# A change to a kernel

A Trainium2 kernel in raw Bass. Each change is traced through the code before it is run; then its result is given, and at the end why.

## The inputs

From the reference program:

~~~python
D_MODEL = 1024
BATCH = 1
SEQ = 256
DEPTH = 2
NSA_HEADS = 8
NSA_HEAD_DIM = 64
NSA_KV_HEADS = 2
NSA_GROUP = NSA_HEADS // NSA_KV_HEADS
NSA_WIDTH = NSA_HEADS * NSA_HEAD_DIM
KV_WIDTH = NSA_KV_HEADS * NSA_HEAD_DIM
CMP_LEN = 32
CMP_STRIDE = 16
CMP_HIDDEN = 256
SLC_LEN = 64
SLC_TOPN = 16
WINDOW = 512
Q_BLOCK = 128
RET_HEADS = 4
RET_HEAD_DIM = 128
RET_WIDTH = RET_HEADS * RET_HEAD_DIM
RET_CHUNK = 128
MEM_LEN = 256
MEM_HEADS = 4
MEM_HEAD_DIM = D_MODEL // MEM_HEADS
D_FF = 2816
EPS = 1e-6
NEG = -1e30
IN_SIZES = (NSA_WIDTH,
            KV_WIDTH, KV_WIDTH,
            KV_WIDTH, KV_WIDTH,
            KV_WIDTH, KV_WIDTH,
            NSA_HEADS * 3,
            RET_WIDTH, RET_WIDTH, RET_WIDTH, RET_WIDTH)
IN_WIDTH = sum(IN_SIZES)
IN_OFFSETS = tuple(int(o) for o in np.cumsum(IN_SIZES)[:-1])
CHUNK = 64
POOL_WIDTH = D_MODEL // 2
POOL_WINDOWS = (2, 4, 8, 16)
N_POOL_GROUPS = len(POOL_WINDOWS)
POOL_GROUP = POOL_WIDTH // N_POOL_GROUPS
HEAD_DIM = 64
def setup_inputs(seed=0):
    out = dict(first_inputs(seed))
    for name, value in second_inputs(seed + 1).items():
        if name != "x":
            out[name + "_2"] = value
    return out
def setup_inputs(seed=0):
    import zlib
    import numpy as np
    out = dict(_drawn_inputs(seed))
    spreads = {}
    factors = {'ffn1_post_g': 2.892,
     'ret_gn_g': 3.911,
     'xa_pre_g': 2.73,
     'ffn2_pre_g': 3.61,
     'ffn2_post_g': 4.885,
     'g_pre_mix_2': 3.092,
     'pool_scale_2': 5.69,
     'g_post_mix_2': 4.824,
     'g_pre_ffn_2': 4.545,
     'g_post_ffn_2': 5.03}
    for name, (base, spread) in spreads.items():
        noise = np.random.default_rng([zlib.crc32(name.encode()), seed]).standard_normal(out[name].shape)
        drawn = base * np.exp(spread * noise) if base else spread * noise
        out[name] = __import__('jax').numpy.asarray(drawn.astype(out[name].dtype))
    for name, factor in factors.items():
        out[name] = (out[name] * factor).astype(out[name].dtype)
    return out
~~~

## The kernel

This version passes the check below. Parts that the changes do not touch are left out, as marked.

~~~python
from contextlib import ExitStack
import numpy as np
import concourse.bass as bass
from concourse import mybir
F32 = mybir.dt.float32
F32R = mybir.dt.float32r
I32 = mybir.dt.int32
ALU = mybir.AluOpType
ACT = mybir.ActivationFunctionType
AX = mybir.AxisListType
T = 256
DM = 1024
# ... lines 13 to 42 left out
    def at(self, *name):
        return self.sem, self.value[name] if self.counted else self.step
# ... lines 45 to 49 left out
    def wait_ge(self, sem, value):
        if self.met.get(sem.name, 0) < value:
            self.met[sem.name] = value
            self.e.wait_ge(sem, value)
# ... lines 54 to 59 left out
def constants():
# ... lines 61 to 77 left out
    half = np.arange(8)
# ... lines 79 to 186 left out
    place, before = [], []
# ... lines 188 to 200 left out
def build(nc, A, out):
    ctx = ExitStack()
    with ctx:
        def sb(name, n, dt=F32):
            return ctx.enter_context(nc.sbuf_tensor(name, [128, n], dt))
        def sem(name):
            return ctx.enter_context(nc.semaphore(name))
        RAW = sb("raw", NRAW * 2048)
        WHI = sb("whi", NSPLIT * 2048, F32R)
        WLO = sb("wlo", NSPLIT * 2048, F32R)
# ... lines 211 to 218 stand in the diff
        HLO = sb("hlo", 2 * 512, F32R)
        CS = sb("cs", 992)
        W2C = sb("w2c", 512)
        SM = sb("sm", 400)
        R = sb("region", NREG)
        small = sb("small2", 392 + 8 + 32)
        PSC2 = sb("pc", 384)
        PS = ctx.enter_context(nc.psum_tensor("ps", [128, 8, 512], F32))
# ... lines 227 to 230 left out
        const_in = {n: Done(sem(n + "_in"), 16) for n in ("ident", "small", "masks", "pe", "ps", "w2", "pos")}
# ... lines 232 to 242 left out
        COS = small[:, 400:416]
        SIN = small[:, 416:432]
        PET = SM[:, 0:64]
        PSC = SM[:, 64:72]
# ... lines 247 to 260 left out
        posf = st[:, 264:266]
        ang = st[:, 268:284]
# ... lines 263 to 268 left out
        pe_in = R[0:64, 7168:7296]
        ps_in = R[0:8, 7296:7424]
        pos_in = R[0:2, 7424:7552].bitcast(I32)
        pos_row = R[0:2, 7552:7680]
# ... lines 273 to 278 stand in the diff
        kvT = R[:, 1024:2048]
        kvv = kvT.rearrange("p (b n) -> p b n", b=4)
        vN = R[:, 2048:2560].rearrange("p (m n) -> p m n", m=2)
# ... lines 282 to 339 left out
        number = {x[0]: i for i, x in enumerate(items)}
        place, before = home_of(items)
        homes = [(WHI[:, i * 2048:(i + 1) * 2048], WLO[:, i * 2048:(i + 1) * 2048]) for i in range(NSPLIT)]
        homes.append((MHI[:, :], MLO[:, :]))
# ... lines 344 to 351 left out
        def gain_of(s, which):
            i = gain_no[s, which] % NG
            return GV[:, i * DM:(i + 1) * DM]
# ... lines 355 to 365 stand in the diff
            return STAGES[s][0]
        FIRST = {"ffn": (("gate", 0), ("up", 0)), "relu": (("ff1", 0), ("ff1", 1)), "hybrid": (("v_r", 0), ("v_r", 1)),
                 "memory": (("wq", 0), ("wq", 1)), "sparse": (("q", 0), ("q", 1))}
        BY_K = {"ffn": False, "relu": False, "hybrid": True, "memory": False, "sparse": True}
        def first_items(s):
            return [number[s, tag, c] for tag, c in FIRST[kind_of(s)]]
        def sync(e):
            q = Queue(e)
            def load(i):
                (s, tag, c), src, k, n = items[i]
                dst = raw_of(i).rearrange("p (k n) -> p k n", k=k)
                if i >= NRAW:
                    q.wait_ge(*dve.at("lo", i - NRAW))
# ... lines 379 to 401 left out
        def gpsimd(e):
            q = Queue(e)
            def tt(o, a, b, op, *names):
                q.wait_ge(*pool.last())
                e.tensor_tensor(o, a, b, op).then_inc(*pool.did(*names))
# ... lines 407 to 433 left out
            def small_loads():
                e.dma_start(pe_in, A["cmp_pe"].rearrange("l c (k a) d -> (l c k) (a d)", a=2)).then_inc(*const_in["pe"].did(("in",)))
                e.dma_start(ps_in, A["pool_scale_2"].rearrange("l (g p) -> (l g) p", p=128)).then_inc(*const_in["ps"].did(("in",)))
                e.dma_start(W2C[:, :].rearrange("p (a d) -> p a d", d=64),
                            A["cmp_w2"].rearrange("l c (k p) d -> p (l c k) d", p=128)).then_inc(*const_in["w2"].did(("in",)))
                e.dma_start(pos_in, A["positions_2"].rearrange("o (m p) -> (o m) p", p=128)).then_inc(*const_in["pos"].did(("in",)))
# ... lines 440 to 445 left out
            def ffn(s):
                relu = kind_of(s) == "relu"
                for j in range(2 if relu else 1, 15 if relu else 10):
                    if s == 0 and j == 1:
                        small_loads()
                    if s in (0, 4) and j == 5:
                        q.wait_ge(*dve.at("hidden", s, 0))
                        q.wait_ge(*pe.at("gate", s, 5))
                        q.wait_ge(*act.at("rope",))
# ... lines 455 to 458 left out
            def hybrid(s):
                l = STAGES[s][1]
                q.wait_ge(*dve.at("hidden", s - 1, 10))
# ... lines 462 to 490 left out
            def sparse(s):
                l = STAGES[s][1]
                q.wait_ge(*dve.at("hidden", s - 1, 15 if l else 10))
# ... lines 494 to 496 left out
                def rope(v, h, *names):
# ... lines 498 to 529 left out
        def scalar(e):
            q = Queue(e)
            at = {"split": 0}
            def put(o, i, f, *names, **kw):
                q.wait_ge(*act.last())
                e.activation(o, i, f, **kw).then_inc(*act.did(*names))
            def split_to(i):
                while at["split"] <= min(i, len(items) - 1):
# ... lines 538 to 540 left out
                    raw, hi = raw_of(n), homes[place[n]][0]
                    q.wait_ge(*raw_in[n % NRAW].at("raw", n))
                    if before[n] is not None:
                        q.wait_ge(*pe.at("used", before[n]))
                    if place[n] == NSPLIT and memory_last(n) is not None:
                        q.wait_ge(*pe.at("used", memory_last(n)))
                    for h in range(2):
                        c = slice(h * k * w // 2, (h + 1) * k * w // 2)
                        put(hi[:, c], raw[:, c], ACT.Copy, ("hi", n, h))
            def take(s, tag, c, ahead=AHEAD):
                split_to(number[s, tag, c] + ahead)
            def square(o, i, ss, scale, *names):
# ... lines 553 to 559 stand in the diff
                square(SQ[:, 0:512], PS[:, 4 + 2 * m, :], ssq[:, 2 * m:2 * m + 1], scale, ("post_sq", s, m, 0))
                q.wait_ge(*dve.at("post_weigh", s, m, 1))
                square(SQ[:, 512:1024], PS[:, 5 + 2 * m, :], ssq[:, 2 * m + 1:2 * m + 2], scale, ("post_sq", s, m, 1))
            def row_square(s, m):
# ... lines 564 to 585 left out
            def ffn(s):
                relu = kind_of(s) == "relu"
                for m in range(2):
                    q.wait_ge(*pe.at("first", s, m))
                    if relu:
                        put(G[:, m, :], PS[:, m, :], ACT.Relu, ("first_g", s, m))
                    else:
                        put(G[:, m, 0:256], PS[:, m, 0:256], ACT.Tanh, ("first_g", s, m), scale=0.5)
                def first_hidden(i):
                    q.wait_ge(*pe.at("first_turned", s, i))
                    put(HH[i], PS[:, i, :], ACT.Copy, ("hidden_hi", s, i))
                for j in range(2 if relu else 1, 16 if relu else 11):
                    if relu:
                        take(s, "ff1", j)
# ... lines 600 to 615 stand in the diff
                            for n in range(2):
                                q.wait_ge(*dve.at("angle", n))
# ... lines 618 to 623 stand in the diff
                    put(HH[j % 2], H[:, j % 2, :], ACT.Copy, ("hidden_hi", s, j))
                take(s, "ff2" if relu else "down", 14 if relu else 9)
                take(s, "ff2" if relu else "down", 15 if relu else 10)
            def eight(s, tag, betweens=()):
                for n in range(2):
                    take(s, tag, n)
                    if n == 1:
                        split_to(number[s, tag, 1] + 3)
# ... lines 632 to 658 left out
            def hybrid(s):
                l = STAGES[s][1]
                for m in range(2):
                    q.wait_ge(*pe.at("first", s, m))
# ... lines 663 to 692 left out
                put(kvT[:, 0:512], PS[:, 7, :], ACT.Copy, ("slc", l))
# ... lines 694 to 700 left out
                for m in range(2):
                    put(gr[:, m * 512:(m + 1) * 512], PS[:, (3, 0)[m], :], ACT.Tanh, ("g_r", l, m), scale=0.5)
                take(s, "win", 0)
                q.wait_ge(*pe.at("win", l))
                put(kvT[:, 512:1024], PS[:, 2, :], ACT.Copy, ("win", l))
# ... lines 706 to 712 stand in the diff
                def fill(slot):
                    for x in HFILL[slot]:
                        if x == "norm":
                            q.wait_ge(*dve.at("ret_centred", l))
# ... lines 717 to 719 left out
                        elif x == "tiles":
                            for m in range(2):
                                halves(s + 0.5, m, 1, m)
                        elif x != "scale":
# ... lines 724 to 749 left out
            def memory(s):
                l = STAGES[s][1]
                def query(c, bank):
                    q.wait_ge(*pe.at("mq", l, c))
                    put(mqT[:, c * 512:(c + 1) * 512], PS[:, bank, :], ACT.Copy, ("mq", l, c))
                def scores(c):
                    o = 2 * (c % 2)
                    q.wait_ge(*dve.at("ms_max", l, c))
                    for m in range(2):
                        put(mP[:, c, m, :], PS[:, c % 2, m * 256:(m + 1) * 256], ACT.Exp, ("ms_exp", l, c, m), scale=0.0625,
                            bias=nb[:, o + m:o + m + 1], accum_out=den[:, o + m:o + m + 1])
                def turned(c):
                    q.wait_ge(*pe.at("ms_turned", l, c))
# ... lines 763 to 769 stand in the diff
                take(s, "wq", 2)
                query(0, 0)
                query(1, 1)
# ... lines 773 to 777 left out
                turned(0)
                scores(2)
                outs(0)
                turned(1)
# ... lines 782 to 790 left out
            def sparse(s):
# ... lines 792 to 803 left out
                for m in range(2):
                    q.wait_ge(*pe.at("first", s, m))
# ... lines 806 to 822 left out
                for m in range(2):
                    w = 128 * (m + 1)
                    q.wait_ge(*pe.at("index", l, m))
                    put(RL[m], PS[:, 4:8, :].rearrange("p b (a n) -> p b a n", a=2)[:, :, :, 0:w], ACT.Relu, ("index", l, m),
                        scale=0.125)
                heads(skT, 0, "skT")
                def fill(slot):
                    for x in SFILL[slot]:
                        if x == "select":
                            continue
                        if x[0] == "u":
# ... lines 834 to 836 left out
                            if c == 1:
                                q.wait_ge(*pe.at("u", l, m))
                                put(U[:, m * 512:(m + 1) * 512], PS[:, 3, :], ACT.Copy, ("u", l, m))
                        elif x[0] == "means":
                            a = x[1]
                            q.wait_ge(*dve.at("sel", l, 1))
                            q.wait_ge(*pe.at("means", l, a))
                            put(DT[:, a * 512:a * 512 + 512], PS[:, 3, :], ACT.Copy, ("means", l, a))
                        else:
# ... lines 846 to 852 stand in the diff
                    fill(2 * u)
                    q.wait_ge(*pe.at("s_turned", l, u, 0))
                    put(sPT[u % 2][:, 0:512], PS[:, 0, :], ACT.Copy, ("s_pt", l, u))
# ... lines 856 to 860 left out
                for n in range(2):
                    take(s, "w_out2", n)
                    if n == 1:
                        split_to(number[s, "w_out2", 1] + 3)
# ... lines 865 to 872 left out
        def vector(e):
            q = Queue(e)
            at = {"split": 0}
            def tt(o, a, b, op, *names):
                q.wait_ge(*dve.last())
                e.tensor_tensor(o, a, b, op).then_inc(*dve.did(*names))
# ... lines 879 to 881 left out
            def stt(o, a, s, b, op0, op1, *names):
                q.wait_ge(*dve.last())
                e.scalar_tensor_tensor(o, a, s, b, op0, op1).then_inc(*dve.did(*names))
            def cp(o, a, *names):
                q.wait_ge(*dve.last())
                e.tensor_copy(o, a).then_inc(*dve.did(*names))
# ... lines 888 to 893 left out
            def split_to(i):
                while at["split"] <= min(i, len(items) - 1):
# ... lines 896 to 898 left out
                    raw, (hi, lo) = raw_of(n), homes[place[n]]
                    for h in range(2):
                        c = slice(h * k * w // 2, (h + 1) * k * w // 2)
                        q.wait_ge(*act.at("hi", n, h))
                        tt(lo[:, c], raw[:, c], hi[:, c].bitcast(F32), ALU.subtract, *([("lo", n)] if h else []))
            def take(s, tag, c, ahead=AHEAD):
                split_to(number[s, tag, c] + ahead)
            def gain_here(s, which):
                i = gain_no[s, which]
# ... lines 908 to 914 stand in the diff
                g = gain_here(s, "post")
                q.wait_ge(*pe.at("y", s - 1, m))
                if h == 0:
# ... lines 918 to 921 left out
                tt(XN[:, tokens(m, h)], PS[:, 4 + 2 * m + h, :], g[:, h * 512:h * 512 + 512], ALU.mult, *names)
            def half_var(m, times, *names):
                ts(var[:, m:m + 1], ssq[:, 2 * m:2 * m + 1], ssq[:, 2 * m + 1:2 * m + 2], times ** -2.0 * EPS, ALU.add, ALU.add, *names)
# ... lines 925 to 969 left out
                halves(s, 1, 1, 3)
                split_to(i1 + 1)
            def small_setup():
# ... lines 973 to 983 stand in the diff
                    tt(ang.rearrange("p (m j) -> p m j", m=2), bc(posf, 8), bm(INV, 2), ALU.mult)
                    ts(nrd, ang, 1.0 / TWO_PI, shift / TWO_PI, ALU.mult, ALU.add)
                    ts(nrd, nrd, ROUND, None, ALU.add)
                    ts(nrd, nrd, ROUND, None, ALU.subtract)
                    for c in (PI_A, PI_B, PI_C):
                        stt(ang, nrd, -c, ang, ALU.mult, ALU.add)
                    ts(ang, ang, shift, None, ALU.add)
                    ts(ang, ang, 3.14159, -3.14159, ALU.min, ALU.max, ("angle", n))
            def ffn(s):
                relu = kind_of(s) == "relu"
                for m in range(2):
                    q.wait_ge(*act.at("first_g", s, m))
                    if relu:
                        tt(HN[:, m, :], G[:, m, :], PS[:, m, :], ALU.mult, ("hn", s, m))
                    else:
                        stt(G[:, 2 + m, 0:256], G[:, m, 0:256], 1.0, PS[:, m, 0:256], ALU.add, ALU.mult)
                        stt(HN[:, m, 0:256], G[:, 2 + m, 0:256], 0.5, PS[:, m, 256:512], ALU.mult, ALU.mult, ("hn", s, m))
                def first_hidden(i):
                    q.wait_ge(*act.at("hidden_hi", s, i))
                    tt(HL[i], PS[:, i, :], HH[i].bitcast(F32), ALU.subtract, ("hidden", s, i))
                def slot_free(j):
                    if j >= (4 if relu else 3):
                        q.wait_ge(*pool.at("hidden", s, j - 2))
                for j in range(2 if relu else 1, 16 if relu else 11):
                    hf = H[:, j % 2, :]
                    if relu:
                        take(s, "ff1", j)
# ... lines 1011 to 1036 stand in the diff
                take(s, "ff2" if relu else "down", 14 if relu else 9)
                take(s, "ff2" if relu else "down", 15 if relu else 10)
            def memory_piece(s, p):
                if p < 8:
                    if p % 2 == 0:
                        take(s, "wk", p // 2)
                elif (p - 8) // 2 % 2 == 0:
                    take(s, "wv", 2 * ((p - 8) // 4) + p % 2, AHEAD - p % 2)
            def maxima(name, l, u, P, w, scale):
                o = 4 * (u % 2)
                red(mx[:, o:o + 4], P[u % 2][:, :, 0:w], ALU.max)
                ts(nb[:, o:o + 4], mx[:, o:o + 4], -scale, None, ALU.mult, ALU.bypass, (name + "_max", l, u))
            def hybrid(s):
# ... lines 1050 to 1117 left out
                for m in range(2):
                    x = XN[:, m * DM:(m + 1) * DM]
                    q.wait_ge(*act.at("mem_sq", l, m))
                    ts(var[:, 0:1], ssq[:, m:m + 1], 1.0 / DM, EPS, ALU.mult, ALU.add, ("mem_var", l, m))
                    q.wait_ge(*pool.at("mem_root", l, m))
                    stt(x, x, rstd[:, m:m + 1], g, ALU.mult, ALU.mult, ("mem_n", l, m), *([("gain", gain_no[s, "mem"])] if m else []))
                for c in range(2):
                    take(s, "g_r", c)
                for m in range(2):
                    q.wait_ge(*act.at("g_r", l, m))
                    v = gr[:, m * 512:(m + 1) * 512]
                    stt(v, v, 1.0, PS[:, (3, 0)[m], :], ALU.add, ALU.mult, ("g_r", l, m))
                cmp_turn(1)
                q.wait_ge(*region_in.at("decay", l))
                q.wait_ge(*pe.at("ret_scores", l))
                tt(ST[:, 0:1024], PS[:, 4:6, :].rearrange("p b n -> p (b n)"), DEC[:, 0:1024], ALU.mult)
                tt(ST[:, 1024:1536], PS[:, 7, :], DEC[:, 1024:1536], ALU.mult, ("ret_scores", l))
                take(s, "win", 0)
# ... lines 1136 to 1142 stand in the diff
                red(rsum, PS[:, 6:8, :].rearrange("p m (h n) -> p m h n", h=4), ALU.add)
                ts(rsum, rsum, 1.0 / 128, None, ALU.mult)
                for m in range(2):
                    tt(xr[:, m, 1], PS[:, 6 + m, :].rearrange("p (h n) -> p h n", h=4), bc(rsum[:, 4 * m:4 * m + 4], 128), ALU.subtract,
                       *([("ret_centred", l)] if m else []))
                def fill(slot):
                    for x in HFILL[slot]:
                        if x == "norm":
                            q.wait_ge(*act.at("ret_square", l))
                            red(rsum, xr[:, :, 0], ALU.add)
                            ts(rvar, rsum, 4.0 / 128, 4.0 * EPS, ALU.mult, ALU.add, ("ret_var", l))
                        elif x == "scale":
                            for m in range(2):
                                q.wait_ge(*pool.at("ret_root", l))
                                tt(xr[:, m, 1], xr[:, m, 1], bc(rsum[:, 4 * m:4 * m + 4], 128), ALU.mult, ("ret_x", l, m))
# ... lines 1158 to 1206 left out
            def fin(s, l, m):
                q.wait_ge(*act.at("fin_sq", l, m))
                ts(var[:, 0:1], ssq[:, m:m + 1], 1.0 / 512, EPS, ALU.mult, ALU.add, ("fin_var", l, m))
                q.wait_ge(*pool.at("fin_root", l, m))
                stt(XN[:, m * DM:m * DM + 512], O_[:, m * 512:(m + 1) * 512], rstd[:, m:m + 1], gain_here(s, "ret")[:, 512:1024], ALU.mult,
                    ALU.mult, ("fin", l, m), *([("gain", gain_no[s, "ret"])] if m else []))
            def memory(s):
                l = STAGES[s][1]
                def scores(c):
# ... lines 1216 to 1218 left out
                    ts(nb[:, o:o + 2], mx[:, o:o + 2], -0.0625, None, ALU.mult, ALU.bypass, ("ms_max", l, c))
                    q.wait_ge(*act.at("ms_exp", l, c, 1))
                    rcp(den[:, o:o + 2], den[:, o:o + 2])
                    for m in range(2):
# ... lines 1223 to 1230 stand in the diff
                scores(1)
                scores(2)
                outs(0)
# ... lines 1234 to 1237 left out
                split_to(number[s, "wo", 1] + 3)
# ... lines 1239 to 1242 left out
            def sparse(s):
# ... lines 1244 to 1256 left out
                def select(m):
# ... lines 1258 to 1261 left out
                    for h in range(8):
                        rh = RL[m][:, h % 4, h // 4, :]
                        stt(sc, rh, iw[:, m, h:h + 1], ch if h == 0 else sc, ALU.mult, ALU.add)
# ... lines 1265 to 1271 left out
                def fill(slot):
                    for x in SFILL[slot]:
                        if x == "select":
                            select(1)
                        elif x[0] == "u" and x[1] == 0:
                            take(s, "u", x[2], AHEAD - x[2])
                        elif x[0] == "pooled":
# ... lines 1279 to 1287 stand in the diff
                    bi = PSC2[:, m * 128:m * 128 + w]
                    q.wait_ge(*pe.at("s_scores", l, u))
                    if u >= 2:
                        q.wait_ge(*pe.at("s_turned", l, u - 2, SUNITS[u - 2][0]))
                    for i in range(2):
                        sv = PS[:, b + i, :].rearrange("p (a n) -> p a n", a=2)[:, :, 0:w]
                        stt(sP[u % 2][:, 2 * i:2 * i + 2, 0:w], sv, 0.125, bm(bi, 2), ALU.mult, ALU.add, ("s_shift", l, u, i))
# ... lines 1295 to 1328 left out
        def tensor(e):
            q = Queue(e)
            def mm(o, l, r, start, stop, *names):
                m = e.matmul(o, l, r, start=start, stop=stop)
                if names:
                    m.then_inc(*pe.did(*names))
            def turned(o, i, k, *names):
                m = e.transpose(o, i, CS[0:k, 0:k])
                if names:
                    m.then_inc(*pe.did(*names))
# ... lines 1339 to 1342 left out
            def weights(i):
                q.wait_ge(*dve.at("lo", i))
                return halves_of(i)
# ... lines 1346 to 1352 left out
            def turn(s):
                it, by_k = first_items(s), BY_K[kind_of(s)]
                def product(m, part):
                    for i, n in enumerate(it):
                        hi, lo = weights(n)
# ... lines 1358 to 1373 left out
                for half in range(2):
                    q.wait_ge(*dve.at("xn", s, 0, half))
# ... lines 1376 to 1378 left out
                for half in range(2):
                    q.wait_ge(*dve.at("xn", s, 1, half))
                    blocks(s, 1, half, 2 + half)
# ... lines 1382 to 1384 left out
            def up_tile(hi, lo, f, bank, half, xh, xl, *names):
                o = PS[:, bank, half * 256:(half + 1) * 256]
                for k in range(8):
                    c = slice(f * 128, (f + 1) * 128)
                    three(o, hi[:, k, c], lo[:, k, c], xh[:, k, :], xl[:, k, :], k == 0, k == 7, *(names if k == 7 else ()))
            def up(s, tag, c, bank, *names, n=2):
                i = number[s, tag, c]
# ... lines 1392 to 1397 stand in the diff
                for n in range(2):
                    c = slice(n * 512, (n + 1) * 512)
                    three(PS[:, 4 + 2 * m + n, :], ah[:, kk, ms], al[:, kk, ms], hi[:, kk, c], lo[:, kk, c], start, stop, *(names if n else ()))
            def down(i, ah, al, first, *names):
                w = weights(i)
                for m in range(2):
                    for kk in range(2):
                        down_part(w, ah, al, m, kk, first and kk == 0, False, *((("used", i), *names) if (m, kk) == (1, 1) else ()))
            def last_downs(s, its, acts, waits, hook=None):
                for n, (i, m, kk) in enumerate(EVEN):
                    if n == 4 and hook:
                        hook()
                    w = weights(its[i])
# ... lines 1411 to 1416 left out
            def eight(s, tag, order, waits, betweens=(), hook=None):
                for n, c in enumerate(order[:2]):
                    q.wait_ge(*waits(c, 1))
                    down(number[s, tag, n], ahv[:, 2 * c:2 * c + 2, :], alv[:, 2 * c:2 * c + 2, :], n == 0)
                    if betweens:
                        betweens[n]()
                its = [number[s, tag, 2], number[s, tag, 3]]
                acts = [(ahv[:, 2 * c:2 * c + 2, :], alv[:, 2 * c:2 * c + 2, :]) for c in order[2:]]
                last_downs(s, its, acts, lambda i, m: waits(order[2 + i], m), hook)
            def turned_pair(src, bank, f0, *names):
                for f in range(2):
                    for m in range(2):
                        turned(PS[:, bank, f * 256 + m * 128:f * 256 + (m + 1) * 128], src[:, m, (f0 + f) * 128:(f0 + f + 1) * 128], 128,
# ... lines 1430 to 1443 stand in the diff
                    turned_pair(HN, i, 2 * i, ("first_turned", s, i))
                def hidden(n):
                    if n < (2 if relu else 1) or n == (15 if relu else 10):
                        return dve.at("hidden", s, n)
                    return pool.at("hidden", s, n)
# ... lines 1449 to 1478 stand in the diff
                        i = number[s, "down", n]
                    if relu or j < 10:
                        q.wait_ge(*hidden(n))
                        down(i, hhv[n % 2], hlv[n % 2], n == 0, ("down", s, n))
                tag, n = ("ff2", 14) if relu else ("down", 9)
                last_downs(s, [number[s, tag, n], number[s, tag, n + 1]], [(hhv[n % 2], hlv[n % 2]), (hhv[(n + 1) % 2], hlv[(n + 1) % 2])],
                           lambda i, m: hidden(n + i))
            def natural(s, tag, banks, w, *names):
                for c in range(2):
                    i = number[s, tag, c]
                    hi, lo = weights(i)
# ... lines 1490 to 1495 left out
            def memory_piece(s, p):
                l = STAGES[s][1]
                if p < 8:
                    c, f = p // 2, p % 2
                    i = number[s, "wk", c]
                    hi, lo = weights(i)
# ... lines 1502 to 1507 left out
                hi, lo = weights(i)
# ... lines 1509 to 1515 left out
            def hybrid(s):
# ... lines 1517 to 1599 left out
                for m in range(2):
                    q.wait_ge(*dve.at("mem_n", l, m))
                    for half in range(2):
                        if m:
                            q.wait_ge(*dve.at("m", l, 0, half))
# ... lines 1605 to 1683 left out
            def memory(s):
# ... lines 1685 to 1704 left out
                def outs(c):
                    q.wait_ge(*act.at("ms_pt", l, c))
                    if c in (1, 2):
                        q.wait_ge(*dve.at("mo", l, c - 1))
# ... lines 1709 to 1720 left out
                hi, lo = weights(i)
                up_tile(hi, lo, 0, 3, 0, ahv, alv)
                scores(0)
                up_tile(hi, lo, 1, 3, 1, ahv, alv, ("used", i), ("mq", l, 3))
# ... lines 1725 to 1738 left out
            def sparse(s):
                l = STAGES[s][1]
                def heads(src, bank, name, *waits):
# ... lines 1742 to 1770 left out
                def fill(slot):
                    for x in SFILL[slot]:
                        if x == "select":
                            continue
                        if x[0] == "u":
                            m, c = x[1:]
                            i = number[s, "u", c]
                            hi, lo = weights(i)
# ... lines 1779 to 1794 left out
                        else:
                            a = x[1]
                            q.wait_ge(*(dve.at("pooled", l, 1) if a else act.at("means", l, 1)))
# ... lines 1798 to 1884 left out
~~~

## The check

Each version is built for the chip and then run in the instruction-level simulator with its race detector on. The run must end, and the outputs must be finite and agree with the reference within bounds. A version can fail by a data race, a semaphore race, a deadlock, NaN or inf, wrong values, a read of memory that it has not written, or a refusal by the build. The simulator fills memory that was never written with NaN and refuses most reads of bytes that still belong to an earlier tile.

## Change 1, to the kernel above

~~~diff
--- before.py
+++ after.py
@@ -211,8 +211,7 @@
         X = sb("xs", 2 * DM)
         GV = sb("gv", NG * DM)
         XN = sb("xn", 2 * DM)
-        AHI = sb("ahi", 8 * T, F32R)
-        ALO = sb("alo", 8 * T, F32R)
+        AHL = sb("ahl", 16 * T, F32R)
         MHI = sb("mhi", 8 * T, F32R)
         MLO = sb("mlo", 8 * T, F32R)
         HHI = sb("hhi", 2 * 512, F32R)
@@ -273,6 +272,12 @@
         H = R[:, 0:1024].rearrange("p (s n) -> p s n", s=2)
         G = R[:, 1024:3072].rearrange("p (s n) -> p s n", s=4)
         HN = R[:, 3072:4096].rearrange("p (m n) -> p m n", m=2)
+        UP, UPB = PS[:, 0:2, 0:256], PS[:, 0:2, 256:512]
+        GATE, GATEB = PS[:, 2:4, 0:256], PS[:, 2:4, 256:512]
+        Gv = [G[:, i, :].rearrange("p (f n) -> p f n", f=2) for i in range(4)]
+        Hv = [H[:, i, :].rearrange("p (f n) -> p f n", f=2) for i in range(2)]
+        def ff1_banks(j):
+            return (UP, UPB) if j % 2 else (GATE, GATEB)
         HH = [HHI[:, i * 512:(i + 1) * 512] for i in range(2)]
         HL = [HLO[:, i * 512:(i + 1) * 512] for i in range(2)]
         qT = R[:, 0:1024].rearrange("p (k n) -> p k n", k=4)
@@ -355,11 +360,12 @@
         def memory_last(i):
             n = [number[s, "wv", 3] for s in (1, 5) if number[s, "wv", 3] < i]
             return n[-1] if n else None
-        def columns(tile, m, half):
-            return tile[:, :].rearrange("p (k n) -> p k n", k=8)[:, half * 4:half * 4 + 4, m * 128:(m + 1) * 128]
+        def columns(view, m, half):
+            return view[:, half * 4:half * 4 + 4, m * 128:(m + 1) * 128]
         def tokens(m, h):
             return slice(m * DM + h * 512, m * DM + h * 512 + 512)
-        ahv, alv = [x[:, :].rearrange("p (k n) -> p k n", k=8) for x in (AHI, ALO)]
+        axv = AHL[:, :].rearrange("p (k n) -> p k n", k=8)
+        ahv, alv = axv[:, :, 0:T], axv[:, :, T:2 * T]
         mhv, mlv = [x[:, :].rearrange("p (k n) -> p k n", k=8) for x in (MHI, MLO)]
         hhv, hlv = [[x[:, :].rearrange("p (k n) -> p k n", k=2) for x in y] for y in (HH, HL)]
         def kind_of(s):
@@ -553,7 +559,7 @@
                 put(o, i, ACT.Square, *names, scale=scale, accum_out=ss)
             def halves(s, m, half, bank, *names):
                 q.wait_ge(*pe.at("a_turned", s, m, half))
-                put(columns(AHI, m, half), PS[:, bank, :].rearrange("p (k n) -> p k n", k=4), ACT.Copy, ("a_hi", s, m, half))
+                put(columns(ahv, m, half), PS[:, bank, :].rearrange("p (k n) -> p k n", k=4), ACT.Copy, ("a_hi", s, m, half))
             def post_first(s, m):
                 scale = 1.0 / (32.0 * TIMES[s])
                 q.wait_ge(*pe.at("y", s - 1, m))
@@ -600,16 +606,26 @@
                         if j == 2:
                             first_hidden(0)
                             first_hidden(1)
+                        if j >= 4:
+                            q.wait_ge(*dve.at("h", s, j - 2))
                         q.wait_ge(*pe.at("ff1", s, j))
-                        put(G[:, j % 2, :], PS[:, j % 4, :], ACT.Relu, ("g", s, j))
+                        z, zb = ff1_banks(j)
+                        if j < 15:
+                            put(Gv[j % 2], zb, ACT.Copy, ("zb", s, j))
+                        else:
+                            put(Gv[j % 2], z, ACT.Relu, ("g", s, j))
                         take(s, "ff2", j - 2)
                     else:
                         take(s, "gate", j)
                         if j == 1:
                             first_hidden(0)
                         take(s, "up", j)
+                        if j >= 3:
+                            q.wait_ge(*dve.at("h", s, j - 2))
                         q.wait_ge(*pe.at("gate", s, j))
-                        put(G[:, j % 2, :], PS[:, 2 * (j % 2), :], ACT.Tanh, ("g", s, j), scale=0.5)
+                        put(Gv[j % 2], GATEB, ACT.Copy, ("gb", s, j))
+                        q.wait_ge(*dve.at("gate", s, j))
+                        put(G[:, 2 + j % 2, :], G[:, j % 2, :], ACT.Tanh, ("g", s, j), scale=0.5)
                         if j == 10:
                             split_to(number[s, "up", 10] + 3)
                         if s == 0 and j == 3:
@@ -618,6 +634,9 @@
                                 put((SIN, COS)[n], ang, ACT.Sin, ("rope",) if n else ("sine",))
                         if j < 10:
                             take(s, "down", j - 1)
+                            q.wait_ge(*pe.at("up", s, j))
+                            q.wait_ge(*dve.at("silu", s, j))
+                            put(Gv[j % 2], UPB, ACT.Copy, ("ub", s, j))
                     q.wait_ge(*dve.at("h", s, j))
                     if j >= 2:
                         q.wait_ge(*pe.at("down", s, j - 2))
@@ -706,7 +725,7 @@
                 for m in range(2):
                     for half in range(2):
                         q.wait_ge(*pe.at("m_turned", l, m, half))
-                        put(columns(MHI, m, half), PS[:, 1 + half, :].rearrange("p (k n) -> p k n", k=4), ACT.Copy,
+                        put(columns(mhv, m, half), PS[:, 1 + half, :].rearrange("p (k n) -> p k n", k=4), ACT.Copy,
                             ("m_hi", l, m, half))
                 q.wait_ge(*pe.at("vN", l))
                 put(vN.rearrange("p m n -> p (m n)"), PS[:, 1, :], ACT.Copy, ("vN", l))
@@ -763,7 +782,7 @@
                     put(mPT[:, c, :, :].rearrange("p k n -> p (k n)"), PS[:, (2, 2, 2, 0)[c], :], ACT.Copy, ("ms_pt", l, c))
                 def outs(c):
                     q.wait_ge(*pe.at("mo", l, c))
-                    put(AHI[:, c * 512:(c + 1) * 512], PS[:, (3, 3, 3, 1)[c], :], ACT.Copy, ("mo_hi", l, c))
+                    put(ahv[:, 2 * c:2 * c + 2, :], PS[:, (3, 3, 3, 1)[c], :].rearrange("p (k n) -> p k n", k=2), ACT.Copy, ("mo_hi", l, c))
                 for m in range(2):
                     q.wait_ge(*pe.at("first", s, m))
                     put(QN[:, m, :], PS[:, m, :], ACT.Copy, ("qn", l, m))
@@ -846,7 +865,7 @@
                             a = x[1]
                             q.wait_ge(*pe.at("pooled", l, a))
                             for g in (2 * a, 2 * a + 1):
-                                put(AHI[:, g * 256:(g + 1) * 256], PS[:, 3, (g % 2) * 256:(g % 2) * 256 + 256], ACT.Copy,
+                                put(ahv[:, g, :], PS[:, 3, (g % 2) * 256:(g % 2) * 256 + 256], ACT.Copy,
                                     ("pooled", l, g), scale=PSC[:, l * 4 + g:l * 4 + g + 1])
                 exps("s", l, 0, 128, sP, 1.0)
                 for u, (m, g) in enumerate(SUNITS):
@@ -908,7 +927,7 @@
                 q.wait_ge(*gain_in[i % NG].at("gain", i))
                 return gain_of(s, which)
             def halves(s, m, half, bank):
-                hi, lo = columns(AHI, m, half), columns(ALO, m, half)
+                hi, lo = columns(ahv, m, half), columns(alv, m, half)
                 q.wait_ge(*act.at("a_hi", s, m, half))
                 tt(lo, PS[:, bank, :].rearrange("p (k n) -> p k n", k=4), hi.bitcast(F32), ALU.subtract, ("a", s, m, half))
             def post_weigh(s, m, h):
@@ -973,11 +992,11 @@
                 q.wait_ge(*const_in["small"].at("in"))
                 q.wait_ge(*const_in["masks"].at("in"))
                 q.wait_ge(*pe.at("pet"))
-                cp(SM[:, 0:72], PS[:, 0, 0:72], ("pet",))
+                cp(SM[:, 0:72], PS[:, 2, 0:72], ("pet",))
                 q.wait_ge(*const_in["pos"].at("in"))
                 cp(pos_row, pos_in, ("pos_row",))
                 q.wait_ge(*pe.at("pos"))
-                cp(posf, PS[:, 0, 128:130], ("posf",))
+                cp(posf, PS[:, 2, 128:130], ("posf",))
                 for n, shift in enumerate((0.0, 0.25 * TWO_PI)):
                     if n:
                         q.wait_ge(*act.at("sine"))
@@ -1011,26 +1030,39 @@
                         if j == 2:
                             first_hidden(0)
                             first_hidden(1)
-                        q.wait_ge(*act.at("g", s, j))
-                        slot_free(j)
-                        tt(hf, G[:, j % 2, :], PS[:, j % 4, :], ALU.mult, ("h", s, j))
+                        z, zb = ff1_banks(j)
+                        if j < 15:
+                            q.wait_ge(*act.at("zb", s, j))
+                            tt(Gv[j % 2], Gv[j % 2], z, ALU.add, ("ff1", s, j))
+                            slot_free(j)
+                            stt(hf, G[:, j % 2, :], 0.0, G[:, j % 2, :], ALU.max, ALU.mult, ("h", s, j))
+                        else:
+                            q.wait_ge(*act.at("g", s, j))
+                            slot_free(j)
+                            tt(Hv[j % 2], Gv[j % 2], z, ALU.mult, ("h", s, j))
                         take(s, "ff2", j - 2)
                     else:
                         take(s, "gate", j)
                         if j == 1:
                             first_hidden(0)
                         take(s, "up", j)
+                        q.wait_ge(*act.at("gb", s, j))
+                        tt(Gv[j % 2], Gv[j % 2], GATE, ALU.add, ("gate", s, j))
                         q.wait_ge(*act.at("g", s, j))
-                        stt(G[:, 2 + j % 2, :], G[:, j % 2, :], 1.0, PS[:, 2 * (j % 2), :], ALU.add, ALU.mult, ("silu", s, j))
+                        stt(G[:, 2 + j % 2, :], G[:, 2 + j % 2, :], 1.0, G[:, j % 2, :], ALU.add, ALU.mult, ("silu", s, j))
                         if j == 10:
                             split_to(number[s, "up", 10] + 3)
-                        slot_free(j)
-                        q.wait_ge(*pe.at("up", s, j))
-                        stt(hf, G[:, 2 + j % 2, :], 0.5, PS[:, 2 * (j % 2) + 1, :], ALU.mult, ALU.mult, ("h", s, j))
+                            slot_free(j)
+                            q.wait_ge(*pe.at("up", s, j))
+                            stt(Hv[j % 2], Gv[2 + j % 2], 0.5, UP, ALU.mult, ALU.mult, ("h", s, j))
+                        else:
+                            take(s, "down", j - 1)
+                            q.wait_ge(*act.at("ub", s, j))
+                            tt(Gv[j % 2], Gv[j % 2], UP, ALU.add, ("up", s, j))
+                            slot_free(j)
+                            stt(hf, G[:, 2 + j % 2, :], 0.5, G[:, j % 2, :], ALU.mult, ALU.mult, ("h", s, j))
                         if s == 0 and j == 3:
                             small_setup()
-                        if j < 10:
-                            take(s, "down", j - 1)
                     if j == (15 if relu else 10):
                         q.wait_ge(*act.at("hidden_hi", s, j))
                         tt(HL[j % 2], hf, HH[j % 2].bitcast(F32), ALU.subtract, ("hidden", s, j))
@@ -1136,7 +1168,7 @@
                 cmp_out(1)
                 for m in range(2):
                     for half in range(2):
-                        hi, lo = columns(MHI, m, half), columns(MLO, m, half)
+                        hi, lo = columns(mhv, m, half), columns(mlv, m, half)
                         q.wait_ge(*act.at("m_hi", l, m, half))
                         tt(lo, PS[:, 1 + half, :].rearrange("p (k n) -> p k n", k=4), hi.bitcast(F32), ALU.subtract, ("m", l, m, half))
                 q.wait_ge(*pe.at("ret_out", l))
@@ -1223,8 +1255,8 @@
                         ts(mP[:, c, m, :], mP[:, c, m, :], den[:, o + m:o + m + 1], None, ALU.mult, ALU.bypass, ("ms", l, c, m))
                 def outs(c):
                     q.wait_ge(*act.at("mo_hi", l, c))
-                    hi, lo = AHI[:, c * 512:(c + 1) * 512], ALO[:, c * 512:(c + 1) * 512]
-                    tt(lo, PS[:, (3, 3, 3, 1)[c], :], hi.bitcast(F32), ALU.subtract, ("mo", l, c))
+                    hi, lo = ahv[:, 2 * c:2 * c + 2, :], alv[:, 2 * c:2 * c + 2, :]
+                    tt(lo, PS[:, (3, 3, 3, 1)[c], :].rearrange("p (k n) -> p k n", k=2), hi.bitcast(F32), ALU.subtract, ("mo", l, c))
                 take(s, "wq", 2)
                 take(s, "wq", 3)
                 scores(0)
@@ -1279,9 +1311,8 @@
                             a = x[1]
                             for g in (2 * a, 2 * a + 1):
                                 q.wait_ge(*act.at("pooled", l, 2 * a + 1))
-                                c = slice(g * 256, (g + 1) * 256)
-                                stt(ALO[:, c], PS[:, 3, (g % 2) * 256:(g % 2) * 256 + 256], PSC[:, l * 4 + g:l * 4 + g + 1],
-                                    AHI[:, c].bitcast(F32), ALU.mult, ALU.subtract, ("pooled", l, g))
+                                stt(alv[:, g, :], PS[:, 3, (g % 2) * 256:(g % 2) * 256 + 256], PSC[:, l * 4 + g:l * 4 + g + 1],
+                                    ahv[:, g, :].bitcast(F32), ALU.mult, ALU.subtract, ("pooled", l, g))
                 def head(u):
                     m, g = SUNITS[u]
                     w, b = 128 * (m + 1), 4 + 2 * (u % 2)
@@ -1392,6 +1423,19 @@
                 hi, lo = weights(i)
                 for f in range(n):
                     up_tile(hi, lo, f, bank, f, ahv, alv, *((("used", i), *names) if f == n - 1 else ()))
+            def wide(i, f, bank, *names):
+                hi, lo = weights(i)
+                c = slice(f * 128, (f + 1) * 128)
+                for k in range(8):
+                    mm(PS[:, bank, :], hi[:, k, c], axv[:, k, :], k == 0, False)
+                    mm(PS[:, bank, 0:256], lo[:, k, c], ahv[:, k, :], False, k == 7, *(names if k == 7 else ()))
+            def wide_pair(i, first, second, *names):
+                wide(i, *first)
+                wide(i, *second, ("used", i), *names)
+            def narrow_pair(i, first, second, *names):
+                hi, lo = weights(i)
+                up_tile(hi, lo, *first, 0, ahv, alv)
+                up_tile(hi, lo, *second, 0, ahv, alv, ("used", i), *names)
             def down_part(w, ah, al, m, kk, start, stop, *names):
                 hi, lo = w
                 ms = slice(m * 128, (m + 1) * 128)
@@ -1430,14 +1474,12 @@
                                *(names if (f, m) == (1, 1) else ()))
             def small_setup():
                 q.wait_ge(*const_in["pe"].at("in"))
-                q.wait_ge(*dve.at("silu", 0, 2))
-                q.wait_ge(*dve.at("hidden", 0, 0))
-                q.wait_ge(*dve.at("h", 0, 2))
-                turned(PS[:, 0, 0:64], pe_in, 64)
+                q.wait_ge(*dve.at("gate", 0, 3))
+                turned(PS[:, 2, 0:64], pe_in, 64)
                 q.wait_ge(*const_in["ps"].at("in"))
-                turned(PS[:, 0, 64:72], ps_in, 8, ("pet",))
+                turned(PS[:, 2, 64:72], ps_in, 8, ("pet",))
                 q.wait_ge(*dve.at("pos_row"))
-                turned(PS[:, 0, 128:130], pos_row, 2, ("pos",))
+                turned(PS[:, 2, 128:130], pos_row, 2, ("pos",))
             def ffn(s):
                 relu = kind_of(s) == "relu"
                 def first_hidden(i):
@@ -1449,30 +1491,33 @@
                 for j in range(2 if relu else 1, 16 if relu else 11):
                     if relu:
                         q.wait_ge(*dve.at("hn", s, 1))
-                        if j >= 6:
-                            q.wait_ge(*dve.at("h", s, j - 4))
-                        elif j >= 4:
-                            q.wait_ge(*dve.at("hidden", s, j - 4))
-                        up(s, "ff1", j, j % 4, ("ff1", s, j))
+                        if j >= 4:
+                            q.wait_ge(*dve.at("ff1", s, j - 2))
+                        elif j == 3:
+                            q.wait_ge(*dve.at("hidden", s, 1))
+                        b = 0 if j % 2 else 2
+                        (wide_pair if j < 15 else narrow_pair)(number[s, "ff1", j], (0, b), (1, b + 1), ("ff1", s, j))
                         if j == 2:
                             first_hidden(0)
                             first_hidden(1)
                         n = j - 2
                         i = number[s, "ff2", n]
                     else:
-                        if j >= 3:
-                            q.wait_ge(*dve.at("silu", s, j - 2))
-                        elif j == 2:
-                            q.wait_ge(*dve.at("hidden", s, 0))
+                        if j >= 2:
+                            q.wait_ge(*dve.at("gate", s, j - 1))
                         if s == 0 and j == 4:
                             q.wait_ge(*dve.at("posf"))
-                        up(s, "gate", j, 2 * (j % 2), ("gate", s, j))
+                        wide_pair(number[s, "gate", j], (0, 2), (1, 3), ("gate", s, j))
                         if j == 1:
                             q.wait_ge(*dve.at("hn", s, 1))
                             first_hidden(0)
-                        if j >= 3:
-                            q.wait_ge(*dve.at("h", s, j - 2))
-                        up(s, "up", j, 2 * (j % 2) + 1, ("up", s, j))
+                            i = number[s, "up", 1]
+                            wide(i, 1, 1)
+                            q.wait_ge(*dve.at("hidden", s, 0))
+                            wide(i, 0, 0, ("used", i), ("up", s, 1))
+                        else:
+                            q.wait_ge(*dve.at("up", s, j - 1))
+                            (wide_pair if j < 10 else narrow_pair)(number[s, "up", j], (1, 1), (0, 0), ("up", s, j))
                         if s == 0 and j == 3:
                             small_setup()
                         n = j - 1
~~~

### Trace

1. The hunks in order:
 - Allocation: `AHI` and `ALO` (each 8*T, F32R) become one `AHL` of 16*T. Total bytes are equal.
 - Views: `UP`/`UPB` are banks 0-1, low/high 256 columns. `GATE`/`GATEB` are banks 2-3. `Gv`, `Hv` and `ff1_banks` are new.
 - `columns` takes a view. `axv` is [128, 8, 512], with `ahv` its low half and `alv` its high half.
 - Scalar `halves`: the destination becomes `ahv`.
 - Scalar `ffn`: new puts `zb`, `gb`, `ub`; Tanh reads SBUF; new waits on dve `gate`, `silu`, `h`.
 - Scalar `m_hi`, `mo_hi`, `pooled`: re-addressed.
 - Vector `halves` and `small_setup`: the latter reads bank 2 instead of bank 0.
 - Vector `ffn`: new adds `ff1`, `gate`, `up`; `take(s, "down", j - 1)` moves ahead of `h`.
 - Vector `m`, `mo`, `pooled`: re-addressed.
 - Tensor: `wide`, `wide_pair`, `narrow_pair`; `small_setup` goes to bank 2; `ffn` gets new banks and waits.

2. Addressing of `AHL`. Block k holds hi at k*512..k*512+255 and lo at k*512+256..k*512+511. `columns(ahv, m, half)` picks four blocks and 128 tokens, the same [128, 4, 128] shape as the bank view. `mo_hi` writes `ahv[:, 2 * c:2 * c + 2, :]` from a [128, 2, 256] view, which is 512 elements on each side. `pooled` uses `ahv[:, g, :]`, 256 wide, and its lo goes to `alv[:, g, :]`. The producers and the readers both use these views, so this part closes.

3. Arithmetic of `wide`. `mm(PS[:, bank, :], hi[:, k, c], axv[:, k, :], k == 0, False)` puts hi*ahi in columns 0:256 and hi*alo in 256:512. The second product adds lo*ahi to 0:256. Is the accumulation kept? The Trainium skill's PSUM page says a first_mm matmul clears the bits of the whole 2 KiB bank and the matmul then sets those of the columns it writes. Only k=0 starts, and it writes all 512 columns, so later products add. The output is one bank and the moving operand 512 wide, both within limits. Columns 256:512 never see stop=True; the same page says last_mm has no observable effect on hardware. Whether a builder check minds is not shown.

4. Layout. Gate uses `(0, 2), (1, 3)`, so f=0 is in bank 2 and f=1 in bank 3, matching `GATE`. Up uses `(1, 1), (0, 0)`, matching `UP`. For ff1, even j uses b=2 and odd j b=0; `ff1_banks(j)` gives `UP` for odd j. `Gv` flattens to f*256+n, the old order within a bank. The results agree: gate sum, tanh(gate/2), (tanh+1)*gate, then times 0.5*up. For relu, max(z,0)*z.

5. Relu banks. j=2 writes banks 2,3; `first_hidden` writes banks 0 and 1; j=3 writes banks 0,1 after `dve.at("hidden", s, 1)`. j=4 returns to banks 2,3 after `dve.at("ff1", s, 2)`. That add itself followed `act.at("zb", s, 2)`, so both readers are done. A middle trip, j=9, waits `ff1` 7. The last, j=15, is narrow on banks 0,1 after `ff1` 13. From j=4 on, ScalarE overwrites `G[:, j % 2]` only after dve `h` j-2. No conflict appears.

6. Gated banks, j=1. Gate 1 fills banks 2,3. PE waits for `hn` s,1, writes the turned bank 0, writes bank 1 (freed by `hn`), then waits for `hidden` s,0 before bank 0. At j=2 gate waits for dve `gate` 1 and up waits for dve `up` 1, each issued after the matching ScalarE copy. The last trip, j=10, has a wide gate and a narrow up after dve `up` 9; ScalarE has no `ub` there and VectorE asks for none. This closes.

7. `G` reuse, j=1: ScalarE `gb` writes G[1]; VectorE adds into it; Tanh writes G[3]; `silu` reads both and writes G[3]. `ub` overwrites G[1] only after `q.wait_ge(*dve.at("silu", s, j))`. VectorE then adds `UP` and forms H. The j=3 copy into G[1] follows `dve.at("h", s, 1)`. Ordered.

8. Bank 2 for the setup transposes. PE waits `dve.at("gate", 0, 3)`, so both reads of banks 2,3 are over. Gate 4 waits for `posf`, after both VectorE copies. No collision.

9. Queue order at s=0, j=3. Can the new `ub` copy always be reached? ScalarE's order is:
 - `put(Gv[1], GATEB, ACT.Copy, ("gb", 0, 3))`, wait dve `gate`, Tanh `("g", 0, 3)`;
 - `if s == 0 and j == 3:` with `q.wait_ge(*dve.at("angle", n))` for n=0,1, then the Sin puts;
 - then `if j < 10:` take down 2, wait pe `up`, wait dve `silu`, `put(Gv[j % 2], UPB, ACT.Copy, ("ub", s, j))`.
 So `ub` (0,3) stands behind the waits for `angle` 0 and `angle` 1.

10. VectorE's order on the same trip:
 - `gate` 3, wait `g` 3, `silu` 3;
 - since 3 < 10: `take(s, "down", 2)`, then `q.wait_ge(*act.at("ub", s, j))`, the add `up`, `h`;
 - only after that `if s == 0 and j == 3: small_setup()`.
 `angle` is produced by `ts(ang, ang, 3.14159, -3.14159, ALU.min, ALU.max, ("angle", n))` inside `small_setup`. That instruction stands behind the wait for `ub` (0,3).

11. Could anything break the loop? ScalarE waits for `angle` 0, produced by VectorE after `ub` (0,3); `ub` (0,3) is produced by ScalarE after `angle` 0. Both waits stand in program order on their own instruction streams, and the overview page of the Trainium skill gives each engine one stream with its own program counter, synchronised only through semaphores. Could `angle` 0 be met by an earlier count? `at` returns the value recorded for the name, or the current step when the object is not counted; a wait for that name would then have to be satisfied by work before `ub`. In the counted case `angle` 0 is numbered after `up` 3 and `h` 3 of VectorE, so no earlier increment can reach it. The uncounted branch belongs to a helper whose surrounding lines are left out; the kernel needs waits on names produced on other queues, so it cannot be the value used in the real build. In the old order VectorE's `h` 3 needed only `g` 3 and pe `up` 3, neither behind `angle`, so the old placement of `small_setup` was reachable. The new `ub` wait closes the cycle.

12. Is anything met earlier? The moved `take(s, "down", j - 1)` waits for `hi` parts. On trips 1 and 2 ScalarE issues the matching take before `ub`, without the rope block, so those trips run. At j=3 that take is also behind the `angle` waits on ScalarE, so VectorE may stop already there if the take needs a new `hi`. Either way it is the same cycle. Steps 5 to 8 found no race on the way.

13. Weighing: addressing, arithmetic and bank ordering hold as far as the lines show. The unfinished stop on columns 256:512 is a slight possible refusal by the builder. The circular wait at s=0, j=3 between `act.at("ub", 0, 3)` and `dve.at("angle", 0)` holds on every schedule, so the forecast is that the kernel stops there in a deadlock.

Verdict before the run: it deadlocks (chance of passing: 3 in 100).

### Result

The version deadlocked.

~~~text
DeadlockException: Deadlock detected!
simulate(): machine quiescent with 40 timeline(s) still parked — deadlock:
  core 0 I-1414: parked on SemWait { wait: SyncWait { sync_type: semaphore, id: 102, ant_name: Some("dve_done"), wait_mode: sem_ge_imm, wait_value: Some(65), wait_reg: None }, receive_overhead_ns: 4 }
  core 0 I-4983: parked on SemWait { wait: SyncWait { sync_type: semaphore, id: 101, ant_name: Some("act_done"), wait_mode: sem_ge_imm, wait_value: Some(48), wait_reg: None }, receive_overhead_ns: 11 }
  core 0 I-694: parked on SemWait { wait: SyncWait { sync_type: semaphore, id: 101, ant_name: Some("act_done"), wait_mode: sem_ge_imm, wait_value: Some(51), wait_reg: None }, receive_overhead_ns: 8 }
  core 0 I-84: parked on SemWait { wait: SyncWait { sync_type: semaphore, id: 102, ant_name: Some("dve_done"), wait_mode: sem_ge_imm, wait_value: Some(51), wait_reg: None }, receive_overhead_ns: 0 }
  core 0 I-9684: parked on SemWait { wait: SyncWait { sync_type: semaphore, id: 102, ant_name: Some("dve_done"), wait_mode: sem_ge_imm, wait_value: Some(55), wait_reg: None }, receive_overhead_ns: 29 }
[cut]
~~~

## Trying a fix

Step 12 found it, with step 11's cycle. Counting back, ScalarE (I-1414) awaits `angle` 0, dve 65; TensorE (I-9684) awaits `pos_row`, 55. VectorE (I-4983) likely awaits the moved take's `hi`, act 48, before `ub`, 50. `small_setup` must precede that take, as before the change.

~~~diff
--- before.py
+++ after.py
@@ -1051,4 +1051,6 @@
                         q.wait_ge(*act.at("g", s, j))
                         stt(G[:, 2 + j % 2, :], G[:, 2 + j % 2, :], 1.0, G[:, j % 2, :], ALU.add, ALU.mult, ("silu", s, j))
+                        if s == 0 and j == 3:
+                            small_setup()
                         if j == 10:
                             split_to(number[s, "up", 10] + 3)
@@ -1062,6 +1064,4 @@
                             slot_free(j)
                             stt(hf, G[:, 2 + j % 2, :], 0.5, G[:, j % 2, :], ALU.mult, ALU.mult, ("h", s, j))
-                        if s == 0 and j == 3:
-                            small_setup()
                     if j == (15 if relu else 10):
                         q.wait_ge(*act.at("hidden_hi", s, j))
~~~

After `silu` 3 VectorE needs only TensorE's transposes, which follow `up` 3 and `gate` 3, and ScalarE's `sine`. Both can run, so `angle` is produced before ScalarE's take and `ub`. The setup now runs while `G[3]` is live; its scratch `st` is likely elsewhere, but its definition is left out. Trips after j=3, the relu stage and the final values have not yet been exercised, so a hidden second fault is the main risk. Chance of passing: 84 in 100.

The patched version passed the check.

The run confirms that `small_setup()` after `silu` 3 ends the deadlock in the simulator; the patched version was not run on a chip. The patch cures the cycle and keeps the wide products, but `h` 3 now stands behind the whole setup. "`small_setup` must precede that take" is too strong: the Sin block could go behind `ub` instead. "Needs only" omits the waits for `const_in`. The place of `st` was a guess.

## Why change 1 failed

Each engine runs its own stream in program order, joined to the others only by semaphores, as the overview page of the Trainium skill has it. Before the change VectorE reached `small_setup()` without any ScalarE instruction that stood behind the `angle` waits, and took `down` 2 only afterwards. After the change the moved take and the `ub` wait stand ahead of `small_setup()`, while ScalarE issues both of their producers only after the `angle` waits. A chip would hang too, since neither engine's wait can be met (not run).

The trace in hindsight. The forecast was right. Steps 9 to 11 decided it, and step 12 rightly left open whether the take or `ub` stops VectorE first. Since the take likely does, the pair `ub` and `angle` that step 13 names is likely not the first stop; the deadlock is the same. Step 11 has one false claim, that the old "`h` 3 needed only `g` 3 and pe `up` 3": `slot_free(3)` also waits for `pool.at("hidden", 0, 1)`. That wait is not behind `angle`, so the conclusion holds. Step 11 also guessed at the left-out helper in dismissing uncounted values. The doubt in steps 3 and 13 about the unfinished stop on columns 256:512 is settled for the build and simulator: the patched version keeps `wide` unchanged.

To carry over. When a change adds or moves a wait between engines, list each engine's stream in order, a loop's one-off blocks included. Check that nothing ahead of an awaited instruction waits, directly or through another engine, for something that the waiting engine issues only after its own wait.
